# Two-layer hybrid block: gated delta rule, gated linear attention, retention, feed-forward

A Trainium2 kernel in raw Bass, and a series of changes to it. Each change is traced through the code, then its result is given.

Each compute engine runs its own program inside a `Fori` over `DEPTH` layers, and semaphores that count up across layers order the engines. Weight units are loaded as fp32 and split into high and low parts, and the tensor engine forms three products per tile of a unit, into `bank[0]` or `bank[1]` where `part` is used and into `bank[(m + 2) % 8]` in `rows`. For the delta rule, query and key tiles of `gqkv` are normalised with reciprocal norms held in `area_a`. A triangular inverse `T` is then built by `JOINS` joins over doubling block sizes, while the gated attention scores of each level are placed into `hPT` in the same `STEPS` loop. The scalar engine does the logarithms, exponentials and many of the bank copies, the vector engine further products, copies and updates, and the pool engine the masking of `G` and other elementwise work.

## The inputs

The reference program's inputs, by name, type and shape:

~~~text
x: float32 [1, 512, 1024]
positions: int32 [1, 512]
norm1_w: float32 [2, 1024]
w_in: float32 [2, 1024, 4104]
hg_lb_logits: float32 [2, 256]
gdn_conv_w: float32 [2, 4, 1536]
gdn_A_log: float32 [2, 4]
gdn_dt_bias: float32 [2, 4]
hg_norm_w: float32 [2, 64]
gdn_norm_w: float32 [2, 128]
w_out: float32 [2, 1024, 1024]
norm2_w: float32 [2, 1024]
w_up: float32 [2, 1024, 5632]
ffn_conv_w: float32 [2, 3, 5632]
ffn_conv_b: float32 [2, 5632]
w_down: float32 [2, 2816, 1024]
final_norm_w: float32 [1024]
~~~

## The kernel

This version passes the check below. Parts that the changes do not touch are left out, as marked.

~~~python
from contextlib import ExitStack
import numpy as np
import concourse.bass as bass
from concourse import mybir
F32 = mybir.dt.float32
F32R = mybir.dt.float32r
I32 = mybir.dt.int32
ACT = mybir.ActivationFunctionType
ALU = mybir.AluOpType
P = 128
D_MODEL = 1024
SEQ = 512
DEPTH = 2
C = 128
NC = SEQ // C
KT = D_MODEL // P
HEADS = 4
D_FF = 2816
FT = D_FF // P
EPS = 1e-6
COPY_UNITS, CONV_UNITS, GATE_UNITS = 10, 12, 10
IN_UNITS = COPY_UNITS + CONV_UNITS + GATE_UNITS
OUT_UNITS = KT
UP_UNITS = 2 * FT
DOWN_UNITS = FT
UNITS = IN_UNITS + OUT_UNITS + UP_UNITS + DOWN_UNITS
CONV0, GATE0 = COPY_UNITS, COPY_UNITS + CONV_UNITS
OUT0, UP0, DOWN0 = IN_UNITS, IN_UNITS + OUT_UNITS, IN_UNITS + OUT_UNITS + UP_UNITS
LEVELS = [1, 2, 4, 8, 16, 32, 64]
JOINS = 4 * (len(LEVELS) - 1)
STEPS = JOINS + 2
GROUPS = HEADS * (len(LEVELS) + 1)
RING = 4
def groups_of(step):
    first = HEADS
    return range(*(GROUPS * max(k - first, 0) // (STEPS - first) for k in (step, step + 1)))
FIRST_STEP = [k for n in range(len(LEVELS)) for k in range(STEPS) if HEADS * n in groups_of(k)]
LEVEL_AFTER = {FIRST_STEP[n - RING + 1]: n for n in range(RING, len(LEVELS))}
CONSTS = {}
# ... lines 40 to 45 left out
N_CONST = _at
PARAMS = {}
# ... lines 48 to 52 left out
N_PARAM = _at
PER_LAYER = dict(
# ... lines 55 to 73 left out
def build(nc, x_in, pos_in, const_in, par_in, lb_in, fin_in, w_in, out):
    ctx = ExitStack()
    with ctx:
        def sb(name, shape, dt=F32, where=ctx):
            return where.enter_context(nc.sbuf_tensor(name, shape, dt))
        s = {name: ctx.enter_context(nc.semaphore(name)) for name in PER_LAYER}
        per = PER_LAYER
        setup_loaded = ctx.enter_context(nc.semaphore("setup_loaded"))
        x_loaded = ctx.enter_context(nc.semaphore("x_loaded"))
        loaded = ctx.enter_context(nc.semaphore("loaded"))
        raw_loaded = [ctx.enter_context(nc.semaphore(f"raw_loaded{i}")) for i in range(2)]
        setup_dve = ctx.enter_context(nc.semaphore("setup_dve"))
        SETUP_ANGLES, SETUP_LB = 16, 18
        setup_act = ctx.enter_context(nc.semaphore("setup_act"))
        stored = ctx.enter_context(nc.semaphore("stored"))
        carrier = ctx.enter_context(nc.semaphore("carrier"))
        def apart(eng):
            eng.sem_inc(carrier)
# ... lines 92 to 112 left out
        bank = [ctx.enter_context(nc.psum_tensor(f"bank{i}", [P, 512], F32)) for i in range(8)]
# ... lines 114 to 125 left out
        def const(name, i=0, n=None):
            a, _n = CONSTS[name]
            n = _n if n is None else n
            return cst[:, a + i * n:a + (i + 1) * n]
        def param(name, i=0, n=1):
            a, _ = PARAMS[name]
            return cur[:, bass.ds(a + i * n, n)] if not isinstance(i, int) else cur[:, a + i * n:a + (i + 1) * n]
        def chunks(ap):
            return ap.rearrange("p (c i) -> p c i", c=NC)
        def per_chunk(ap):
            return ap.unsqueeze(1).broadcast_to([P, NC, C])
        def even_blocks(ap, half):
            return ap.rearrange("p (g s) -> p g s", s=2 * half)[:, :, 0:half]
        def columns(ap, odd):
            return ap.rearrange("p c (i two) -> p c i two", two=2)[:, :, :, odd:odd + 1]
        def per_token(ap):
            return ap.unsqueeze(2).broadcast_to([P, ap.shape[1], C])
        LO, HI = slice(0, C // 2), slice(C // 2, C)
# ... lines 144 to 149 left out
        G = k_out
# ... lines 151 to 158 left out
        PT = area_a[:, 0:4, :]
        k_tok, v_tok = area_a[:, 4:6, :], area_b[:, 6:8, :]
        SU = area_b[:, 8:10, :]
# ... lines 162 to 173 left out
        def hc(ap):
            return ap.rearrange("p (h c) -> p h c", h=HEADS)
# ... lines 176 to 197 left out
        def _(pool):
            tt = nc.gpsimd.tensor_tensor
            def pair_squares(L, which):
                for k in range(0, KT, 2):
                    pool.wait_ge(s["x_squared"], L * per["x_squared"] + 8 * which + k + 2)
                    tt(gqkv[:, k, :], gqkv[:, k, :], gqkv[:, k + 1, :], ALU.add).then_inc(s["squares_paired"], 1)
            def norm_lo(L, which):
                for k in range(1, KT, 2):
                    pool.wait_ge(s["h_hi_ready"], L * per["h_hi_ready"] + 8 * which + k + 1)
                    tt(h_lo[:, k, :], gqkv[:, k, :], h_hi[:, k, :].bitcast(F32),
                       ALU.subtract).then_inc(s["h_lo_odd_ready"], 1)
            with pool.Fori(0, DEPTH) as L:
# ... lines 210 to 215 left out
                def level_diff(n):
                    half = LEVELS[n]
                    X = X_ring[n % RING].rearrange("p (g s) -> p g s", s=2 * half)
                    b = hb.rearrange("p (g s) -> p g s", s=2 * half)
                    ref = b[:, :, half - 1:half].broadcast_to([P, 2 * SEQ // (2 * half), half])
                    if n >= RING:
                        pool.wait_ge(s["hg_scores"], L * per["hg_scores"] + 4 * (n - RING + 1))
                    tt(X[:, :, 0:half], ref, b[:, :, 0:half], ALU.subtract)
                    tt(X[:, :, half:], b[:, :, half:], ref, ALU.subtract).then_inc(s["level_diff"], 1)
# ... lines 225 to 229 left out
                for h in range(HEADS):
# ... lines 231 to 234 left out
                    one, smallest = per_chunk(ident), per_chunk(const("lvl", 0, C))
                    pool.wait_ge(s["g_attn_ready"], L * per["g_attn_ready"] + h + 1)
                    pool.wait_ge(s["q_in_ready"], L * per["q_in_ready"] + h + 1)
                    tt(columns(R3, 1), columns(G3, 1), columns(smallest, 1), ALU.mult).then_inc(s["g_smallest"], 1)
                    pool.wait_ge(s["g_smallest"], L * per["g_smallest"] + h + 1)
                    tt(columns(R3, 1), columns(one, 1), columns(R3, 1), ALU.subtract).then_inc(s["inv_first"], 1)
                for k in range(JOINS):
                    if k >= 2:
                        pool.wait_ge(s["gt_product"], L * per["gt_product"] + k - 1)
                    else:
                        pool.wait_ge(s["kv_turned"], L * per["kv_turned"] + 4)
                    tt(chunks(ml_ring[:, k % 2, :]), chunks(G[:, k % 4, :]), per_chunk(const("lvl", 1 + k // 4, C)),
                       ALU.mult).then_inc(s["g_level"], 1)
# ... lines 248 to 268 left out
        def _(act):
            A = nc.scalar.activation
            def split_hi(q, u):
                act.wait_ge(raw_loaded[u], 16 * q + 16)
                A(w_hi[:, u, :], raw[:, u, :], ACT.Copy).then_inc(s["hi_ready"], 1)
            def norm(L, which, meanwhile=None):
                nc.scalar.preload_act_table_set("natural_log_exp_and_others")
                for k in range(KT):
                    if which == 0:
                        act.wait_ge(s["x_after_ffn"], L * per["x_after_ffn"] + k + 1)
                    else:
                        act.wait_ge(s["x_after_mixer"], L * per["x_after_mixer"] + k + 1)
                    A(gqkv[:, k, :], x[:, k, :], ACT.Square).then_inc(s["x_squared"], 1)
                if meanwhile:
                    meanwhile()
                act.wait_ge(s["x_mean_square"], L * per["x_mean_square"] + which + 1)
                A(rstd[:, :], bank[2][:, :], ACT.Ln, bias=EPS).then_inc(s["rstd_log"], 1)
                act.wait_ge(s["rstd_log"], L * per["rstd_log"] + which + 1)
                A(rstd[:, :], rstd[:, :], ACT.Exp, scale=-0.5).then_inc(s["rstd_ready"], 1)
            def norm_hi(L, which):
                for k in range(KT):
                    act.wait_ge(s["x_normed"], L * per["x_normed"] + 8 * which + k + 1)
                    A(h_hi[:, k, :], gqkv[:, k, :], ACT.Copy).then_inc(s["h_hi_ready"], 1)
            act.wait_ge(setup_dve, SETUP_ANGLES)
            A(sin_t[:, :], sin_t[:, :], ACT.Sin).then_inc(setup_act, 1)
            A(cos_t[:, :], cos_t[:, :], ACT.Sin).then_inc(setup_act, 1)
            nc.scalar.preload_act_table_set("natural_log_exp_and_others")
            act.wait_ge(setup_dve, SETUP_LB)
            A(lbw[:, 0:4], lbw[:, 0:4], ACT.Exp).then_inc(setup_act, 1)
            with act.Fori(0, DEPTH) as L:
                def split_first():
                    for u in range(2):
                        split_hi(L * (UNITS // 2), u)
                    act.wait_ge(s["params_copied"], L * per["params_copied"] + 1)
                    A(wab[:, :, 0:8], param("w_ab", 0, KT * 8).rearrange("p (k n) -> p k n", k=KT),
                      ACT.Copy).then_inc(s["wab_hi_ready"], 1)
# ... lines 305 to 307 left out
                def copy_unit(i, u):
                    act.wait_ge(s["unit_used"], L * per["unit_used"] + 2 * i + u + 1)
                    split_hi(q0 + i + 1, u)
                    A(cp[:, 2 * i + u, :], bank[u][:, :], ACT.Copy).then_inc(s["bank_copied"], 1)
                def spread_exps(h):
                    act.wait_ge(s["b_diff_ready"], L * per["b_diff_ready"] + h + 1)
                    A(e_b[:, h, :], bank[2 + h][:, :], ACT.Exp).then_inc(s["exp_b_ready"], 1)
                    A(decay[:, h, :], decay[:, h, :], ACT.Exp).then_inc(s["decay_exp"], 1)
                copy_unit(0, 0)
                copy_unit(0, 1)
                act.wait_ge(s["gate_dve_step"], L * per["gate_dve_step"] + 2)
                A(sp, za, ACT.Abs).then_inc(s["gate_act_step"], 1)
                act.wait_ge(s["gate_act_step"], L * per["gate_act_step"] + 1)
                A(sp, sp, ACT.Exp, scale=-1.0).then_inc(s["gate_act_step"], 1)
                act.wait_ge(s["gate_act_step"], L * per["gate_act_step"] + 2)
                A(sp, sp, ACT.Ln, bias=1.0).then_inc(s["gate_act_step"], 1)
                A(e_a[:, 0:4], param("a_log", 0, 4), ACT.Exp).then_inc(s["gate_act_step"], 1)
                act.wait_ge(s["gate_dve_step"], L * per["gate_dve_step"] + 3)
                A(nb, nb, ACT.Exp).then_inc(s["gate_act_step"], 1)
                copy_unit(1, 0)
                act.wait_ge(s["gate_dve_step"], L * per["gate_dve_step"] + 8)
                A(e_tok, btok, ACT.Exp).then_inc(s["gate_act_step"], 1)
                spread_exps(0)
                spread_exps(1)
# ... lines 332 to 334 left out
                act.wait_ge(s["gate_dve_step"], L * per["gate_dve_step"] + 13)
                A(ko, dko, ACT.Exp).then_inc(s["gate_act_step"], 1)
                A(w_dec, bl, ACT.Exp).then_inc(s["gate_act_step"], 1)
                copy_unit(2, 0)
                act.wait_ge(s["hg_dve_step"], L * per["hg_dve_step"] + 1)
                A(hE, hE, ACT.Exp).then_inc(s["hg_act_step"], 1)
                act.wait_ge(s["hg_act_step"], L * per["hg_act_step"] + 1)
                A(hl, hE, ACT.Ln, bias=1.0).then_inc(s["hg_act_step"], 1)
                copy_unit(2, 1)
                act.wait_ge(s["hg_dve_step"], L * per["hg_dve_step"] + 3)
                A(hf, hs, ACT.Exp, scale=-1.0).then_inc(s["hg_act_step"], 1)
                copy_unit(3, 0)
                act.wait_ge(s["hg_dve_step"], L * per["hg_dve_step"] + 6)
                A(hk, hk, ACT.Exp).then_inc(s["hg_act_step"], 1)
                copy_unit(3, 1)
                act.wait_ge(s["hg_dve_step"], L * per["hg_dve_step"] + 9)
                A(hf, hf, ACT.Ln).then_inc(s["hg_act_step"], 1)
                copy_unit(4, 0)
                copy_unit(4, 1)
                nc.scalar.preload_act_table_set("silu_and_others")
                act.wait_ge(s["hg_dve_step"], L * per["hg_dve_step"] + 12)
                with act.Fori(0, CONV_UNITS // 2) as i:
                    for u in range(2):
                        act.wait_ge(s["unit_used"], L * per["unit_used"] + CONV0 + 2 * i + u + 1)
                        apart(act)
                        A(gqkv[:, 2 * i + u, :], bank[u][:, :], ACT.Copy,
                          scale=param("gdn_conv", (2 * i + u) * 4 + 3)).then_inc(s["conv_last_tap"], 1)
                        split_hi(q0 + CONV0 // 2 + i + 1, u)
                        act.wait_ge(s["conv_done"], L * per["conv_done"] + 2 * i + u + 1)
                        apart(act)
                        A(gqkv[:, 2 * i + u, :], gqkv[:, 2 * i + u, :], ACT.Silu).then_inc(s["qkv_silu"], 1)
                with act.Fori(0, 4) as i:
                    for u in range(2):
                        act.wait_ge(s["unit_used"], L * per["unit_used"] + GATE0 + 2 * i + u + 1)
                        split_hi(q0 + GATE0 // 2 + i + 1, u)
                        A(gate[:, 2 * i + u, :], bank[u][:, :], ACT.Silu).then_inc(s["bank_copied"], 1)
                        act.wait_ge(s["qkv_silu"], L * per["qkv_silu"] + 2 * i + u + 1)
                        apart(act)
                        A(area_a[:, bass.ds(2 * i + u, 1), :], gqkv[:, bass.ds(2 * i + u, 1), :],
                          ACT.Square).then_inc(s["l2_squared"], 1)
                def l2_rnorm(h):
                    for t in (h, 4 + h):
                        A(area_a[:, t, :], area_a[:, t, :], ACT.Ln, bias=EPS).then_inc(s["l2_log"], 1)
                    for n, t in enumerate((h, 4 + h)):
                        act.wait_ge(s["l2_log"], L * per["l2_log"] + 2 * h + n + 1)
                        A(area_a[:, t, :], area_a[:, t, :], ACT.Exp, scale=-0.5).then_inc(s["l2_rnorm"], 1)
                for u in range(2):
                    if u:
                        nc.scalar.preload_act_table_set("natural_log_exp_and_others")
                        act.wait_ge(s["l2_copied"], L * per["l2_copied"] + 8)
                        l2_rnorm(0)
                        l2_rnorm(1)
                        nc.scalar.preload_act_table_set("silu_and_others")
                    act.wait_ge(s["unit_used"], L * per["unit_used"] + GATE0 + 8 + u + 1)
                    split_hi(q0 + GATE0 // 2 + 5, u)
                    A(gate[:, 8 + u, :], bank[u][:, :], ACT.Silu).then_inc(s["bank_copied"], 1)
                nc.scalar.preload_act_table_set("natural_log_exp_and_others")
                def level_exp(n):
                    act.wait_ge(s["level_diff"], L * per["level_diff"] + n + 1)
                    A(X_ring[n % RING], X_ring[n % RING], ACT.Exp).then_inc(s["level_exp"], 1)
                l2_rnorm(2)
                l2_rnorm(3)
                level_exp(0)
                level_exp(1)
                for h in range(HEADS):
                    act.wait_ge(s["q_in_ready"], L * per["q_in_ready"] + h + 1)
                    A(columns(chunks(R[:, h, :]), 0), columns(per_chunk(ident), 0),
                      ACT.Copy).then_inc(s["inv_even_columns"], 1)
                for h in range(HEADS):
                    act.wait_ge(s["inv_first_turned"], L * per["inv_first_turned"] + h + 1)
                    A(T[:, h, :], bank[4 + h % 2][:, :], ACT.Copy).then_inc(s["inv_t_first"], 1)
                for k in range(STEPS):
                    if k < JOINS:
                        act.wait_ge(s["gt_product"], L * per["gt_product"] + k + 1)
# ... lines 409 to 423 left out
                for h in range(HEADS):
                    act.wait_ge(s["kcd_product"], L * per["kcd_product"] + h + 1)
                    A(kcd[:, h, :], bank[6 + h % 2][:, :], ACT.Copy, scale=-1.0).then_inc(s["kcd_ready"], 1)
                act.wait_ge(s["hg_dve_step"], L * per["hg_dve_step"] + 13)
                A(hk_out, hk_out, ACT.Exp).then_inc(s["hg_act_step"], 1)
                A(hq_in, hb, ACT.Exp).then_inc(s["hg_act_step"], 1)
                A(hw[:, 0:8], hbl[:, 0:8], ACT.Exp).then_inc(s["hg_act_step"], 1)
                for c in range(NC):
                    act.wait_ge(s["v_new_product"], L * per["v_new_product"] + c + 1)
# ... lines 433 to 438 left out
                def square_out(t):
                    A(sq_ring[:, t % 4, :], oT[:, t, :], ACT.Square).then_inc(s["out_squared"], 1)
                def out_rstd(t):
                    act.wait_ge(s["out_mean_square"], L * per["out_mean_square"] + t + 1)
                    A(rs_ring[t % 4], bank[t % 2][:, :], ACT.Ln, bias=EPS).then_inc(s["out_log"], 1)
                    act.wait_ge(s["out_log"], L * per["out_log"] + t + 1)
                    A(rs_ring[t % 4], rs_ring[t % 4], ACT.Exp, scale=-0.5).then_inc(s["out_rstd"], 1)
                def out_hi(t):
                    act.wait_ge(s["out_gated"], L * per["out_gated"] + t + 1)
                    A(h_hi[:, t, :], oT[:, t, :], ACT.Copy).then_inc(s["mix_hi_ready"], 1)
# ... lines 449 to 485 left out
                with act.Fori(0, FT) as i:
                    for u, dst in ((0, cg), (1, cv)):
                        act.wait_ge(s["unit_used"], L * per["unit_used"] + UP0 + 2 * i + u + 1)
                        split_hi(q0 + UP0 // 2 + i + 1, u)
                        A(dst[:, :], bank[u][:, :], ACT.Identity,
                          scale=param("ffn_conv", (2 * i + u) * 3 + 2),
                          bias=param("ffn_bias", 2 * i + u)).then_inc(s["ffn_last_tap"], 1)
                        if u == 0:
                            act.wait_ge(s["ffn_conv_done"], L * per["ffn_conv_done"] + 2 * i + 1)
# ... lines 495 to 503 left out
        def _(dve):
            tt, ts, stt = nc.vector.tensor_tensor, nc.vector.tensor_scalar, nc.vector.scalar_tensor_tensor
            def split_lo(L, k, u):
                dve.wait_ge(s["hi_ready"], L * per["hi_ready"] + k + 1)
                tt(w_lo[:, u, :], raw[:, u, :], w_hi[:, u, :].bitcast(F32),
                   ALU.subtract).then_inc(s["lo_ready"], 1)
            def norm(L, which, weight, meanwhile=None, split=True):
                if meanwhile:
                    meanwhile()
                dve.wait_ge(s["rstd_ready"], L * per["rstd_ready"] + which + 1)
                for k in range(KT):
                    stt(gqkv[:, k, :], x[:, k, :], weight(k), rstd[:, :], ALU.mult,
                        ALU.mult).then_inc(s["x_normed"], 1)
                    if k % 2 and split:
                        dve.wait_ge(s["h_hi_ready"], L * per["h_hi_ready"] + 8 * which + k)
                        tt(h_lo[:, k - 1, :], gqkv[:, k - 1, :], h_hi[:, k - 1, :].bitcast(F32),
                           ALU.subtract).then_inc(s["h_lo_even_ready"], 1)
            steps = [0]
            dve.wait_ge(setup_loaded, 48)
            def once(ins):
                ins.then_inc(setup_dve, 1)
                steps[0] += 1
                dve.wait_ge(setup_dve, steps[0])
# ... lines 527 to 532 left out
            def in_turn(ins):
                ins.then_inc(setup_dve, 1)
                steps[0] += 1
                dve.wait_ge(setup_dve, steps[0] - 1)
# ... lines 537 to 570 left out
            with dve.Fori(0, DEPTH) as L:
# ... lines 572 to 591 left out
                tt(hc(za), abc[:, :, 0:4].rearrange("p c h -> p h c"),
                   param("dt_bias", 0, 4).unsqueeze(2).broadcast_to([P, HEADS, NC]), ALU.add).then_inc(gd, 1)
                ts(hc(nb), abc[:, :, 4:8].rearrange("p c h -> p h c"), -1.0, 80.0, ALU.mult, ALU.min).then_inc(gd, 1)
                dve.wait_ge(s["gate_act_step"], L * per["gate_act_step"] + 3)
                stt(sp, za, 0.0, sp, ALU.max, ALU.add).then_inc(gd, 1)
                dve.wait_ge(s["gate_act_step"], L * per["gate_act_step"] + 4)
                dve.wait_ge(s["gate_dve_step"], L * per["gate_dve_step"] + 4)
# ... lines 599 to 602 left out
                dve.wait_ge(s["gate_dve_step"], L * per["gate_dve_step"] + 6)
                nc.vector.reciprocal(beta, nb).then_inc(gd, 1)
                split_lo(L, 4, 0)
                dve.wait_ge(s["b_token_major"], L * per["b_token_major"] + 1)
                nc.vector.tensor_copy(btok, bank[6][:, 64:80]).then_inc(gd, 1)
                dve.wait_ge(s["gate_dve_step"], L * per["gate_dve_step"] + 8)
                for h in range(HEADS):
                    dve.wait_ge(s["b_spread"], L * per["b_spread"] + h + 1)
                    nc.vector.tensor_copy(hc(bl)[:, h, :], chunks(bank[2 + h][:, :])[:, :, C - 1]).then_inc(gd, 1)
                    for c in range(NC):
                        ins = ts(decay[:, h, c * C:(c + 1) * C], bank[2 + h][:, c * C:(c + 1) * C],
# ... lines 614 to 619 left out
                dve.wait_ge(s["gate_act_step"], L * per["gate_act_step"] + 6)
                tt(be, beta, e_tok, ALU.mult).then_inc(gd, 1)
                hd = s["hg_dve_step"]
                split_lo(L, 6, 0)
# ... lines 624 to 661 left out
                with dve.Fori(0, CONV_UNITS // 2) as i:
                    for u in range(2):
                        n = 2 * i + u
                        for tap in range(1, 4):
# ... lines 666 to 670 left out
                            stt(o, bank[u][:, 0:SEQ - tap].unsqueeze(1), param("gdn_conv", n * 4 + 3 - tap), o,
                                ALU.mult, ALU.add).then_inc(s["conv_mid_taps"] if tap < 3 else s["conv_done"], 1)
                        split_lo(L, CONV0 + n + 2, u)
                with dve.Fori(0, 4) as i:
                    for u in range(2):
                        split_lo(L, GATE0 + 2 * i + 2 + u, u)
                    for u in range(2):
                        dve.wait_ge(s["l2_summed"], L * per["l2_summed"] + 2 * i + u + 1)
                        apart(dve)
                        nc.vector.tensor_copy(area_a[:, bass.ds(2 * i + u, 1), :],
                                              bank[2 + u][:, :].unsqueeze(1)).then_inc(s["l2_copied"], 1)
                split_lo(L, GATE0 + 10, 0)
                dve.wait_ge(s["decay_masked"], L * per["decay_masked"] + 4)
                for h in range(HEADS):
                    dve.wait_ge(s["beta_spread"], L * per["beta_spread"] + h + 1)
                    tt(beta_decay[:, h, :], bank[4 + h][:, :], decay[:, h, :],
                       ALU.mult).then_inc(s["beta_decay_ready"], 1)
                def norm_qk(h):
                    for n, t in enumerate((h, 4 + h)):
                        dve.wait_ge(s["l2_rnorm"], L * per["l2_rnorm"] + 2 * h + n + 1)
                        stt(gqkv[:, t, :], gqkv[:, t, :], float(P) ** -0.5 if t < 4 else 1.0, area_a[:, t, :],
                            ALU.mult, ALU.mult).then_inc(s["qk_normed"], 1)
                norm_qk(0)
                norm_qk(1)
                split_lo(L, GATE0 + 11, 1)
                dve.wait_ge(s["gate_dve_step"], L * per["gate_dve_step"] + 14)
                def level_qk(n):
                    half = LEVELS[n]
                    X, k3, q3 = (a.rearrange("p (g s) -> p g s", s=2 * half) for a in (X_ring[n % RING], hk, hq))
                    dve.wait_ge(s["level_exp"], L * per["level_exp"] + n + 1)
                    tt(X[:, :, 0:half], X[:, :, 0:half], k3[:, :, 0:half], ALU.mult)
                    tt(X[:, :, half:], X[:, :, half:], q3[:, :, half:], ALU.mult).then_inc(s["level_qk"], 1)
                def place(g):
                    n, h = g // HEADS, g % HEADS
                    mask = const("lvl", n, C) if n < len(LEVELS) else ident
                    dve.wait_ge(s["hg_scores"], L * per["hg_scores"] + g + 1)
                    if n:
                        dve.wait_ge(s["hg_scores_placed"], L * per["hg_scores_placed"] + g - HEADS + 1)
                    else:
                        dve.wait_ge(s["hg_scores_cleared"], L * per["hg_scores_cleared"] + 1)
                    apart(dve)
                    to, src, mask4 = chunks(hPT[:, h, :]), chunks(bank[6 + g % 2][:, :]), per_chunk(mask.bitcast(I32))
                    if n < len(LEVELS):
                        if n == len(LEVELS) - 1:
                            to, src, mask4 = to[LO], src[LO], mask4[LO]
                        to, src, mask4 = (a.rearrange("p c (g s) -> p c g s", s=2 * LEVELS[n])[:, :, :, LEVELS[n]:]
                                          for a in (to, src, mask4))
                    nc.vector.copy_predicated(to, mask4, src).then_inc(s["hg_scores_placed"], 1)
                for h in range(HEADS):
                    e = h % 2
                    dve.wait_ge(s["kk_qk_products"], L * per["kk_qk_products"] + h + 1)
                    dve.wait_ge(s["qk_normed"], L * per["qk_normed"] + 2 * h + 2)
                    dve.wait_ge(s["beta_decay_ready"], L * per["beta_decay_ready"] + h + 1)
                    tt(G[:, h, :], bank[e][:, :], beta_decay[:, h, :], ALU.mult).then_inc(s["kk_decayed"], 1)
                    dve.wait_ge(s["kk_decayed"], L * per["kk_decayed"] + h + 1)
                    tt(attn[:, h, :], bank[2 + e][:, :], decay[:, h, :], ALU.mult).then_inc(s["g_attn_ready"], 1)
                    if h < 2:
                        norm_qk(h + 2)
                    if h == 1:
                        for g in range(HEADS):
                            dve.wait_ge(s["kv_turned"], L * per["kv_turned"] + g + 1)
                            tt(chunks(v_b[:, g, :]), chunks(bank[4 + g][:, :]), per_token(hc(beta)[:, g, :]),
                               ALU.mult).then_inc(s["kv_turned_read"], 1)
                level_qk(0)
                for k in range(STEPS):
                    if 1 <= k < JOINS + 1:
                        dve.wait_ge(s["tgt_product"], L * per["tgt_product"] + k)
                        if k < 5:
                            dve.wait_ge(s["inv_t_first"], L * per["inv_t_first"] + k)
                        else:
                            dve.wait_ge(s["inv_t_updated"], L * per["inv_t_updated"] + k - 4)
                        half = LEVELS[1 + (k - 1) // 4]
                        rows_of = slice(0, P) if half < C // 2 else HI
                        to_join = even_blocks(T[rows_of, (k - 1) % 4, :], half)
                        tt(to_join, to_join, even_blocks(bank[2 + (k - 1) % 2][rows_of, :], half),
                           ALU.subtract).then_inc(s["inv_t_updated"], 1)
                    for g in groups_of(k):
                        place(g)
                    if k < HEADS:
                        dve.wait_ge(s["kv_turned"], L * per["kv_turned"] + 4 + k + 1)
                        tt(chunks(k_be[:, k, :]), chunks(bank[6 + k % 2][:, :]), per_token(hc(be)[:, k, :]),
                           ALU.mult).then_inc(s["kv_turned_read"], 1)
                    if k in (4, 6, 8):
                        level_qk(k // 2 - 1)
                    if k - 5 in LEVEL_AFTER:
                        level_qk(LEVEL_AFTER[k - 5])
                bc = hb.rearrange("p (c i) -> p c i", i=C)
# ... lines 758 to 791 left out
                tt(rqk[:, 3, :], rqk[:, 3, :], scratch[:, 1, :], ALU.add).then_inc(s["rot_done"], 1)
                def states(to, first_bank, w_of, summed, per_sum, done, per_done):
                    for t in range(2):
                        dve.wait_ge(summed, L * per_sum + t + 1)
                        st = to[:, t, 0:3 * P].rearrange("p (c n) -> p c n", c=3)
                        tt(st, bank[first_bank + t][:, 0:3 * P].rearrange("p (c n) -> p c n", c=3),
                           const("blocks").unsqueeze(1).broadcast_to([P, 3, P]), ALU.mult).then_inc(done, 1)
                        for c in range(1, 3):
                            dve.wait_ge(done, L * per_done + 3 * t + c)
                            stt(st[:, c, :], st[:, c - 1, :], w_of(t, c), st[:, c, :], ALU.mult,
                                ALU.add).then_inc(done, 1)
# ... lines 803 to 859 left out
        def _(pe):
            mm = nc.tensor.matmul
            def norm(L, which):
                for k in range(0, KT, 2):
                    pe.wait_ge(s["squares_paired"], L * per["squares_paired"] + 4 * which + k // 2 + 1)
                    ins = mm(bank[2][:, :], const("mean_model"), gqkv[:, k, :], start=k == 0, stop=k == KT - 2)
                ins.then_inc(s["x_mean_square"], 1)
            def three(dst, hi, lo, b_hi, b_lo, start, stop):
                mm(dst, hi, b_hi, start=start, stop=False)
                mm(dst, hi, b_lo, start=False, stop=False)
                return mm(dst, lo, b_hi, start=False, stop=stop)
            def part(u, kt):
                o = slice(kt * P, (kt + 1) * P)
                return three(bank[u][:, :], w_hi[:, u, o], w_lo[:, u, o], h_hi[:, kt, :], h_lo[:, kt, :],
                             kt == 0, kt == KT - 1)
            def unit(L, k, u):
                pe.wait_ge(s["lo_ready"], L * per["lo_ready"] + k + 1)
                for kt in range(KT):
                    ins = part(u, kt)
                ins.then_inc(s["unit_used"], 1)
            def first_unit(L, k, normed_before, gates=False):
                pe.wait_ge(s["lo_ready"], L * per["lo_ready"] + k + 1)
                if gates:
                    pe.wait_ge(s["wab_lo_ready"], L * per["wab_lo_ready"] + 1)
                for kt in range(KT):
                    if kt % 2:
                        pe.wait_ge(s["h_lo_odd_ready"], L * per["h_lo_odd_ready"] + (normed_before + kt + 1) // 2)
                    else:
                        pe.wait_ge(s["h_lo_even_ready"], L * per["h_lo_even_ready"] + (normed_before + kt) // 2 + 1)
                    if gates:
                        mm(bank[6][0:16, :], wab[:, kt, :], h_hi[:, kt, :], start=kt == 0, stop=False)
                        ab = mm(bank[6][0:16, :], wab[:, kt, :], h_lo[:, kt, :], start=False, stop=kt == KT - 1)
                    ins = part(0, kt)
                if gates:
                    ab.then_inc(s["ab_projected"], 1)
                ins.then_inc(s["unit_used"], 1)
            def rows(L, k, u, b_hi, b_lo, start, stop, last=None, over_up=False, tiles=range(KT)):
                pe.wait_ge(s["lo_ready"], L * per["lo_ready"] + k + 1)
                for m in tiles:
                    if over_up and m >= KT - 2:
                        pe.wait_ge(s["ffn_conv_done"], L * per["ffn_conv_done"] + UP_UNITS - (KT - 1 - m))
                    o = slice(m * P, (m + 1) * P)
                    ins = three(bank[(m + 2) % 8][:, :], w_hi[:, u, o], w_lo[:, u, o], b_hi, b_lo, start, stop)
                    if last and m < KT - 1:
                        ins.then_inc(last, 1)
                if KT - 1 in tiles:
                    ins.then_inc(s["unit_used"], 1)
            pe.wait_ge(loaded, 48)
            with pe.Fori(0, DEPTH) as L:
# ... lines 909 to 949 left out
                with pe.Fori(1, 4) as i:
# ... lines 951 to 953 left out
                    for u in range(2):
                        pe.wait_ge(s["l2_copied"], L * per["l2_copied"] + 2 * i + u - 1)
                        pe.wait_ge(s["l2_squared"], L * per["l2_squared"] + 2 * i + u + 1)
                        mm(bank[2 + u][:, :], const("ones"), area_a[:, bass.ds(2 * i + u, 1), :], start=True,
# ... lines 958 to 967 left out
                unit(L, GATE0 + 9, 1)
                def turn(dst, src):
                    for c in range(NC):
                        o = slice(c * C, (c + 1) * C)
                        ins = nc.tensor.transpose(dst[:, o], src[:, o], ident)
                    return ins
                pe.wait_ge(s["qkv_silu"], L * per["qkv_silu"] + 12)
                pe.wait_ge(s["beta_decay_ready"], L * per["beta_decay_ready"] + 4)
                for h in range(HEADS):
                    turn(bank[4 + h], gqkv[:, 8 + h, :]).then_inc(s["kv_turned"], 1)
                pe.wait_ge(s["bank_copied"], L * per["bank_copied"] + COPY_UNITS + GATE_UNITS)
                pe.wait_ge(s["l2_copied"], L * per["l2_copied"] + 8)
                for h in range(HEADS):
                    e = h % 2
                    pe.wait_ge(s["qk_normed"], L * per["qk_normed"] + 2 * h + 2)
                    if h >= 2:
                        pe.wait_ge(s["g_attn_ready"], L * per["g_attn_ready"] + h - 1)
                    for c in range(NC):
                        o = slice(c * C, (c + 1) * C)
                        mm(bank[2 + e][:, o], gqkv[:, 4 + h, o], gqkv[:, h, o], start=True, stop=True)
                        ins = mm(bank[e][:, o], gqkv[:, 4 + h, o], gqkv[:, 4 + h, o], start=True, stop=True)
                    ins.then_inc(s["kk_qk_products"], 1)
                for h in range(2):
                    pe.wait_ge(s["kv_turned_read"], L * per["kv_turned_read"] + h + 3)
                    turn(bank[6 + h], gqkv[:, 4 + h, :]).then_inc(s["kv_turned"], 1)
                for h in range(HEADS):
                    pe.wait_ge(s["g_attn_ready"], L * per["g_attn_ready"] + min(h + 3, 4))
                    pe.wait_ge(s["inv_first"], L * per["inv_first"] + h + 1)
                    pe.wait_ge(s["inv_even_columns"], L * per["inv_even_columns"] + h + 1)
                    if h >= 2:
                        pe.wait_ge(s["inv_t_first"], L * per["inv_t_first"] + h - 1)
                    turn(bank[4 + h % 2], R[:, h, :]).then_inc(s["inv_first_turned"], 1)
                def join_p(k):
                    h = k % 4
                    pe.wait_ge(s["g_level"], L * per["g_level"] + k + 1)
                    if k < 4:
                        pe.wait_ge(s["inv_t_first"], L * per["inv_t_first"] + h + 1)
                    else:
                        pe.wait_ge(s["inv_t_updated"], L * per["inv_t_updated"] + k - 3)
                    if k >= 2:
                        pe.wait_ge(s["gt_copied"], L * per["gt_copied"] + k - 1)
                    if k >= JOINS - HEADS:
                        apart(pe)
                    for c in range(NC):
                        o = slice(c * C, (c + 1) * C)
                        lo, hi = slice(c * C, c * C + C // 2), slice(c * C + C // 2, c * C + C)
                        if k < JOINS - HEADS:
                            ins = mm(bank[k % 2][:, o], ml_ring[:, k % 2, o], T[:, h, o], start=True, stop=True)
                        else:
                            ins = mm(bank[k % 2][HI, lo], ml_ring[LO, k % 2, hi], T[LO, h, lo], start=True, stop=True)
                    ins.then_inc(s["gt_product"], 1)
                def join_tp(k):
                    h = k % 4
                    pe.wait_ge(s["gt_copied"], L * per["gt_copied"] + k + 1)
                    if k >= 4:
                        pe.wait_ge(s["inv_r_updated"], L * per["inv_r_updated"] + k - 3)
                    if k >= 2:
                        pe.wait_ge(s["inv_t_updated"], L * per["inv_t_updated"] + k - 1)
                    if k >= JOINS - HEADS:
                        apart(pe)
                    for c in range(NC):
                        o = slice(c * C, (c + 1) * C)
                        lo, hi = slice(c * C, c * C + C // 2), slice(c * C + C // 2, c * C + C)
                        if k < JOINS - HEADS:
                            ins = mm(bank[2 + k % 2][:, o], R[:, h, o], p_ring[:, k % 2, o], start=True, stop=True)
                        else:
                            ins = mm(bank[2 + k % 2][HI, lo], R[HI, h, hi], p_ring[HI, k % 2, lo],
                                     start=True, stop=True)
                    ins.then_inc(s["tgt_product"], 1)
                def join_x(k):
                    pe.wait_ge(s["inv_t_updated"], L * per["inv_t_updated"] + k + 1)
                    if k >= 2:
                        pe.wait_ge(s["inv_r_updated"], L * per["inv_r_updated"] + k - 1)
                    else:
                        pe.wait_ge(s["inv_t_first"], L * per["inv_t_first"] + 4)
                    turn(bank[4 + k % 2], T[:, k % 4, :]).then_inc(s["inv_turned"], 1)
                def scores(g):
# ... lines 1045 to 1051 left out
                    X = X_ring[n % RING]
# ... lines 1053 to 1063 left out
                for k in range(STEPS):
                    if k in (2, 3):
                        pe.wait_ge(s["kv_turned_read"], L * per["kv_turned_read"] + 4 + k - 1)
                        turn(bank[6 + k % 2], gqkv[:, 4 + k, :]).then_inc(s["kv_turned"], 1)
                    if k == 4:
                        pe.wait_ge(s["kv_turned_read"], L * per["kv_turned_read"] + 8)
                    if k < JOINS:
                        join_p(k)
# ... lines 1072 to 1075 left out
                    for g in groups_of(k):
                        scores(g)
                pe.wait_ge(s["inv_t_updated"], L * per["inv_t_updated"] + JOINS)
                pe.wait_ge(s["inv_r_updated"], L * per["inv_r_updated"] + JOINS)
                for h in range(HEADS):
                    turn(bank[2 + h], gqkv[:, 4 + h, :]).then_inc(s["k_turned_again"], 1)
                pe.wait_ge(s["hg_scores_placed"], L * per["hg_scores_placed"] + GROUPS)
                for h in range(HEADS):
# ... lines 1084 to 1124 left out
                def sums(first_bank, k_of, v_of, done):
                    for t in range(2):
                        for c in range(NC - 1):
                            o = slice(c * C, (c + 1) * C)
                            ins = mm(bank[first_bank + t][:, c * P:(c + 1) * P], k_of[:, t, o], v_of[:, t, o],
                                     start=True, stop=True)
                        ins.then_inc(done, 1)
# ... lines 1132 to 1145 left out
                def ret_scores(h):
                    r = slice(64 * (h % 2), 64 * (h % 2) + 64)
                    for c in range(NC):
                        o = slice(c * C, (c + 1) * C)
                        ins = mm(bank[h % 2][:, o], rk[r, h // 2, o], rq[r, h // 2, o], start=True, stop=True)
                    ins.then_inc(s["ret_scores"], 1)
# ... lines 1152 to 1164 left out
                def mean_square(t):
                    pe.wait_ge(s["out_squared"], L * per["out_squared"] + t + 1)
                    if t >= 2:
                        pe.wait_ge(s["out_log"], L * per["out_log"] + t - 1)
                    mm(bank[t % 2][:, :], const("mean128" if t < 4 else "mean64"), sq_ring[:, t % 4, :], start=True,
                       stop=True).then_inc(s["out_mean_square"], 1)
# ... lines 1171 to 1225 left out
def constants():
# ... lines 1227 to 1229 left out
    def put(name, a):
        at, n = CONSTS[name]
        col[:, at:at + n] = np.asarray(a, f8).reshape(P, n)
# ... lines 1233 to 1261 left out
    put("inv_freq", np.tile(inv, 4)[:, None])
    return col
def kernel(**inputs):
# ... lines 1265 to 1267 left out
    def tiles(v):
        return v.reshape(-1, P).T
# ... lines 1270 to 1274 left out
    for layer in range(DEPTH):
# ... lines 1276 to 1287 left out
        hgn = np.tile(a["hg_norm_w"][layer], 2)[:, None]
# ... lines 1289 to 1303 left out
    args = [nc.dram_tensor(k, v.shape, mybir.dt.from_np(v.dtype), kind="ExternalInput").ap()
            for k, v in arrays.items()]
    args.append(nc.dram_tensor("out_t", (P, KT, SEQ), F32, kind="ExternalOutput").ap())
# ... lines 1307 to 1310 left out
~~~

## The check

Each version is built for the chip and then run in the instruction-level simulator with its race detector on. The run must end, and the outputs must be finite and agree with the reference within bounds. A version can fail by a data race (a PSUM bank conflict among them), a semaphore race, a deadlock, NaN or inf, wrong values, a read of memory that it has not written, or a refusal by the build. The simulator fills memory that was never written with NaN and refuses most reads of bytes that still belong to an earlier tile.

## Change 1, to the kernel above

~~~diff
--- before.py
+++ after.py
@@ -392,8 +392,13 @@
                 def level_exp(n):
                     act.wait_ge(s["level_diff"], L * per["level_diff"] + n + 1)
                     A(X_ring[n % RING], X_ring[n % RING], ACT.Exp).then_inc(s["level_exp"], 1)
-                l2_rnorm(2)
-                l2_rnorm(3)
+                act.wait_ge(s["l2_copied"], L * per["l2_copied"] + 8)
+                for h in range(HEADS):
+                    for t in (h, 4 + h):
+                        A(area_a[:, t, :], area_a[:, t, :], ACT.Ln, bias=EPS).then_inc(s["l2_log"], 1)
+                    for n, t in enumerate((h, 4 + h)):
+                        act.wait_ge(s["l2_log"], L * per["l2_log"] + 2 * h + n + 1)
+                        A(area_a[:, t, :], area_a[:, t, :], ACT.Exp, scale=-0.5).then_inc(s["l2_rnorm"], 1)
                 level_exp(0)
                 level_exp(1)
                 for h in range(HEADS):
~~~

The change replaces `l2_rnorm(2)` and `l2_rnorm(3)` with a wait on `l2_copied` and an inline loop over all `HEADS`, leaving the calls in the gate loop. Two things are to be checked: whether each tile of `area_a` goes through `Ln` and `Exp` exactly once per layer, and whether the increments of `l2_log` and `l2_rnorm` per layer match the counts their waits assume.

`l2_rnorm(0)` and `l2_rnorm(1)` still run under `if u:` in the gate loop and treat tiles 0, 4, 1 and 5 of `area_a`. The new loop over `HEADS` treats tiles 0 to 7. Four tiles therefore pass through `Ln` and `Exp` twice, the second time on finished reciprocal norms.

`l2_log` and `l2_rnorm` each rise by 4 + 8 = 12 per layer, while the index `2 * h + n + 1` ends at 8. In the first layer the new loop's wait for `l2_log` 1 is met by the old increments and holds nothing back.

On the vector engine `norm_qk(0)` reads `area_a[:, 0, :]` once `l2_rnorm` is 1, which the gate loop's `Exp` supplies. The new loop's first `Ln` overwrites that tile. Its wait, `l2_copied` + 8, is met by the eighth `tensor_copy`, which is issued ahead of `split_lo(L, GATE0 + 10, 0)`, four `beta_decay` products and `norm_qk(0)`. That wait does not reach the read, so the scalar engine's write races with it before the twice-treated norms can show as wrong values.

Verdict: it fails with a data race.

Result: the version failed with a data race.

~~~text
RaceCondition: Single-core race (core 0)
WRITE(area_a) without proper synchronization with prior op READ(area_a) which is DVE instruction #176, but this WRITE is only synchronized with DVE instructions through #170.
Prior Instruction I-1935 : DVE TensorScalarPtr wait:S[l2_rnorm]>=R[DVE_tmp_1932] out=[dt.float32@gqkv_set:[[6144, 128], [1, 512]]] in=[dt.float32@gqkv_set:[[6144, 128], [1, 512]], 0.08838834764831845, dt.float32@area_a_set:[[6144, 128], [1, 512]]] op0=AluOpType.mult reverse0=False op1=AluOpType.mult reverse1=False apply_transpose=False is_tensor_scalar_addr=False is_scalar_tensor_tensor=True is_tensor_tensor_scan=False negate_second_output=False  update:S[qk_normed]++1
[cut]
~~~

## Change 2, to the kernel above

~~~diff
--- before.py
+++ after.py
@@ -716,21 +716,20 @@
                         to, src, mask4 = (a.rearrange("p c (g s) -> p c g s", s=2 * LEVELS[n])[:, :, :, LEVELS[n]:]
                                           for a in (to, src, mask4))
                     nc.vector.copy_predicated(to, mask4, src).then_inc(s["hg_scores_placed"], 1)
-                for h in range(HEADS):
-                    e = h % 2
-                    dve.wait_ge(s["kk_qk_products"], L * per["kk_qk_products"] + h + 1)
-                    dve.wait_ge(s["qk_normed"], L * per["qk_normed"] + 2 * h + 2)
-                    dve.wait_ge(s["beta_decay_ready"], L * per["beta_decay_ready"] + h + 1)
-                    tt(G[:, h, :], bank[e][:, :], beta_decay[:, h, :], ALU.mult).then_inc(s["kk_decayed"], 1)
-                    dve.wait_ge(s["kk_decayed"], L * per["kk_decayed"] + h + 1)
-                    tt(attn[:, h, :], bank[2 + e][:, :], decay[:, h, :], ALU.mult).then_inc(s["g_attn_ready"], 1)
-                    if h < 2:
-                        norm_qk(h + 2)
-                    if h == 1:
-                        for g in range(HEADS):
-                            dve.wait_ge(s["kv_turned"], L * per["kv_turned"] + g + 1)
-                            tt(chunks(v_b[:, g, :]), chunks(bank[4 + g][:, :]), per_token(hc(beta)[:, g, :]),
-                               ALU.mult).then_inc(s["kv_turned_read"], 1)
+                for h in range(HEADS + 1):
+                    if h < HEADS:
+                        for n, t in enumerate((h, 4 + h)):
+                            dve.wait_ge(s["l2_rnorm"], L * per["l2_rnorm"] + 2 * h + n + 1)
+                            stt(gqkv[:, t, :], gqkv[:, t, :], float(P) ** -0.5 if t < 4 else 1.0, area_a[:, t, :],
+                                ALU.mult, ALU.mult).then_inc(s["qk_normed"], 1)
+                    if h:
+                        g, e = h - 1, (h - 1) % 2
+                        dve.wait_ge(s["kk_qk_products"], L * per["kk_qk_products"] + g + 1)
+                        dve.wait_ge(s["qk_normed"], L * per["qk_normed"] + 2 * g + 2)
+                        dve.wait_ge(s["beta_decay_ready"], L * per["beta_decay_ready"] + g + 1)
+                        tt(G[:, g, :], bank[e][:, :], beta_decay[:, g, :], ALU.mult).then_inc(s["kk_decayed"], 1)
+                        dve.wait_ge(s["kk_decayed"], L * per["kk_decayed"] + g + 1)
+                        tt(attn[:, g, :], bank[2 + e][:, :], decay[:, g, :], ALU.mult).then_inc(s["g_attn_ready"], 1)
                 level_qk(0)
                 for k in range(STEPS):
                     if 1 <= k < JOINS + 1:
~~~

The change rewrites the vector engine's head loop to normalise head `h` before decaying head `h - 1`, without the `norm_qk` calls and `v_b` products it held. Two things are to be checked: whether each query and key tile of `gqkv` is normalised exactly once per layer, and whether `v_b` is written and `kv_turned_read` reaches every count the tensor engine awaits.

`norm_qk(0)` and `norm_qk(1)` are still called ahead of `split_lo(L, GATE0 + 11, 1)`. The new loop normalises heads 0 to 3 itself, so tiles 0, 4, 1 and 5 of `gqkv` are scaled twice and `qk_normed` rises by 12. At `h` = 0 the new `stt` reads `gqkv[:, 0, :]`, which `norm_qk(0)` wrote on the same engine. Its own wait is `l2_rnorm` 1, a scalar-engine count that was met before `norm_qk(0)` wrote; no `qk_normed` wait stands between the two. The Trainium skill's VectorE page says the pipeline drain does not make such a read safe. Other vector instructions lie between, which that page measured as removing the stale read, but the double scaling would be wrong on a chip too.

The diff also deletes the four `v_b` products and their `kv_turned_read` increments. The tensor engine then waits for 3 before its fifth turn, while the first `k_be` product, which would give 1, waits for `kv_turned` 5 with only 4 given. That circle would deadlock, but the vector engine meets the unordered `gqkv` read first, ahead of `STEPS`.

Verdict: it fails with a data race.

Result: the version failed with a data race.

~~~text
RaceCondition: Single-core race (core 0)
READ(gqkv) without proper synchronization with prior op WRITE(gqkv) which is DVE instruction #176, but this READ is only synchronized with DVE instructions through #170.
Prior Instruction I-1922 : DVE TensorScalarPtr wait:S[l2_rnorm]>=R[DVE_tmp_1919] out=[dt.float32@gqkv_set:[[6144, 128], [1, 512]]] in=[dt.float32@gqkv_set:[[6144, 128], [1, 512]], 0.08838834764831845, dt.float32@area_a_set:[[6144, 128], [1, 512]]] op0=AluOpType.mult reverse0=False op1=AluOpType.mult reverse1=False apply_transpose=False is_tensor_scalar_addr=False is_scalar_tensor_tensor=True is_tensor_tensor_scan=False negate_second_output=False  update:S[qk_normed]++1
[cut]
~~~

## Change 3, to the kernel above

This one passes the check and is taken as given; some later changes start from it.

~~~diff
--- before.py
+++ after.py
@@ -372,19 +372,7 @@
                         apart(act)
                         A(area_a[:, bass.ds(2 * i + u, 1), :], gqkv[:, bass.ds(2 * i + u, 1), :],
                           ACT.Square).then_inc(s["l2_squared"], 1)
-                def l2_rnorm(h):
-                    for t in (h, 4 + h):
-                        A(area_a[:, t, :], area_a[:, t, :], ACT.Ln, bias=EPS).then_inc(s["l2_log"], 1)
-                    for n, t in enumerate((h, 4 + h)):
-                        act.wait_ge(s["l2_log"], L * per["l2_log"] + 2 * h + n + 1)
-                        A(area_a[:, t, :], area_a[:, t, :], ACT.Exp, scale=-0.5).then_inc(s["l2_rnorm"], 1)
                 for u in range(2):
-                    if u:
-                        nc.scalar.preload_act_table_set("natural_log_exp_and_others")
-                        act.wait_ge(s["l2_copied"], L * per["l2_copied"] + 8)
-                        l2_rnorm(0)
-                        l2_rnorm(1)
-                        nc.scalar.preload_act_table_set("silu_and_others")
                     act.wait_ge(s["unit_used"], L * per["unit_used"] + GATE0 + 8 + u + 1)
                     split_hi(q0 + GATE0 // 2 + 5, u)
                     A(gate[:, 8 + u, :], bank[u][:, :], ACT.Silu).then_inc(s["bank_copied"], 1)
@@ -392,8 +380,13 @@
                 def level_exp(n):
                     act.wait_ge(s["level_diff"], L * per["level_diff"] + n + 1)
                     A(X_ring[n % RING], X_ring[n % RING], ACT.Exp).then_inc(s["level_exp"], 1)
-                l2_rnorm(2)
-                l2_rnorm(3)
+                act.wait_ge(s["l2_copied"], L * per["l2_copied"] + 8)
+                for h in range(HEADS):
+                    for t in (h, 4 + h):
+                        A(area_a[:, t, :], area_a[:, t, :], ACT.Ln, bias=EPS).then_inc(s["l2_log"], 1)
+                    for n, t in enumerate((h, 4 + h)):
+                        act.wait_ge(s["l2_log"], L * per["l2_log"] + 2 * h + n + 1)
+                        A(area_a[:, t, :], area_a[:, t, :], ACT.Exp, scale=-0.5).then_inc(s["l2_rnorm"], 1)
                 level_exp(0)
                 level_exp(1)
                 for h in range(HEADS):
@@ -685,15 +678,12 @@
                     dve.wait_ge(s["beta_spread"], L * per["beta_spread"] + h + 1)
                     tt(beta_decay[:, h, :], bank[4 + h][:, :], decay[:, h, :],
                        ALU.mult).then_inc(s["beta_decay_ready"], 1)
-                def norm_qk(h):
-                    for n, t in enumerate((h, 4 + h)):
-                        dve.wait_ge(s["l2_rnorm"], L * per["l2_rnorm"] + 2 * h + n + 1)
-                        stt(gqkv[:, t, :], gqkv[:, t, :], float(P) ** -0.5 if t < 4 else 1.0, area_a[:, t, :],
-                            ALU.mult, ALU.mult).then_inc(s["qk_normed"], 1)
-                norm_qk(0)
-                norm_qk(1)
                 split_lo(L, GATE0 + 11, 1)
                 dve.wait_ge(s["gate_dve_step"], L * per["gate_dve_step"] + 14)
+                for h in range(HEADS):
+                    dve.wait_ge(s["kv_turned"], L * per["kv_turned"] + h + 1)
+                    tt(chunks(v_b[:, h, :]), chunks(bank[4 + h][:, :]), per_token(hc(beta)[:, h, :]),
+                       ALU.mult).then_inc(s["kv_turned_read"], 1)
                 def level_qk(n):
                     half = LEVELS[n]
                     X, k3, q3 = (a.rearrange("p (g s) -> p g s", s=2 * half) for a in (X_ring[n % RING], hk, hq))
@@ -716,21 +706,20 @@
                         to, src, mask4 = (a.rearrange("p c (g s) -> p c g s", s=2 * LEVELS[n])[:, :, :, LEVELS[n]:]
                                           for a in (to, src, mask4))
                     nc.vector.copy_predicated(to, mask4, src).then_inc(s["hg_scores_placed"], 1)
-                for h in range(HEADS):
-                    e = h % 2
-                    dve.wait_ge(s["kk_qk_products"], L * per["kk_qk_products"] + h + 1)
-                    dve.wait_ge(s["qk_normed"], L * per["qk_normed"] + 2 * h + 2)
-                    dve.wait_ge(s["beta_decay_ready"], L * per["beta_decay_ready"] + h + 1)
-                    tt(G[:, h, :], bank[e][:, :], beta_decay[:, h, :], ALU.mult).then_inc(s["kk_decayed"], 1)
-                    dve.wait_ge(s["kk_decayed"], L * per["kk_decayed"] + h + 1)
-                    tt(attn[:, h, :], bank[2 + e][:, :], decay[:, h, :], ALU.mult).then_inc(s["g_attn_ready"], 1)
-                    if h < 2:
-                        norm_qk(h + 2)
-                    if h == 1:
-                        for g in range(HEADS):
-                            dve.wait_ge(s["kv_turned"], L * per["kv_turned"] + g + 1)
-                            tt(chunks(v_b[:, g, :]), chunks(bank[4 + g][:, :]), per_token(hc(beta)[:, g, :]),
-                               ALU.mult).then_inc(s["kv_turned_read"], 1)
+                for h in range(HEADS + 1):
+                    if h < HEADS:
+                        for n, t in enumerate((h, 4 + h)):
+                            dve.wait_ge(s["l2_rnorm"], L * per["l2_rnorm"] + 2 * h + n + 1)
+                            stt(gqkv[:, t, :], gqkv[:, t, :], float(P) ** -0.5 if t < 4 else 1.0, area_a[:, t, :],
+                                ALU.mult, ALU.mult).then_inc(s["qk_normed"], 1)
+                    if h:
+                        g, e = h - 1, (h - 1) % 2
+                        dve.wait_ge(s["kk_qk_products"], L * per["kk_qk_products"] + g + 1)
+                        dve.wait_ge(s["qk_normed"], L * per["qk_normed"] + 2 * g + 2)
+                        dve.wait_ge(s["beta_decay_ready"], L * per["beta_decay_ready"] + g + 1)
+                        tt(G[:, g, :], bank[e][:, :], beta_decay[:, g, :], ALU.mult).then_inc(s["kk_decayed"], 1)
+                        dve.wait_ge(s["kk_decayed"], L * per["kk_decayed"] + g + 1)
+                        tt(attn[:, g, :], bank[2 + e][:, :], decay[:, g, :], ALU.mult).then_inc(s["g_attn_ready"], 1)
                 level_qk(0)
                 for k in range(STEPS):
                     if 1 <= k < JOINS + 1:
@@ -988,7 +977,6 @@
                         ins = mm(bank[e][:, o], gqkv[:, 4 + h, o], gqkv[:, 4 + h, o], start=True, stop=True)
                     ins.then_inc(s["kk_qk_products"], 1)
                 for h in range(2):
-                    pe.wait_ge(s["kv_turned_read"], L * per["kv_turned_read"] + h + 3)
                     turn(bank[6 + h], gqkv[:, 4 + h, :]).then_inc(s["kv_turned"], 1)
                 for h in range(HEADS):
                     pe.wait_ge(s["g_attn_ready"], L * per["g_attn_ready"] + min(h + 3, 4))
~~~

## Change 4, to the kernel above

~~~diff
--- before.py
+++ after.py
@@ -988,7 +988,6 @@
                         ins = mm(bank[e][:, o], gqkv[:, 4 + h, o], gqkv[:, 4 + h, o], start=True, stop=True)
                     ins.then_inc(s["kk_qk_products"], 1)
                 for h in range(2):
-                    pe.wait_ge(s["kv_turned_read"], L * per["kv_turned_read"] + h + 3)
                     turn(bank[6 + h], gqkv[:, 4 + h, :]).then_inc(s["kv_turned"], 1)
                 for h in range(HEADS):
                     pe.wait_ge(s["g_attn_ready"], L * per["g_attn_ready"] + min(h + 3, 4))
~~~

The change removes the tensor engine's wait on `kv_turned_read` before the first two key tiles are turned into `bank[6]` and `bank[7]`. Two things are to be checked: whether the remaining waits place those `turn` calls after the `v_b` products have read both banks, and whether the `kv_turned_read` waits in the `STEPS` loop still guard the next two turns.

The `v_b` products stand in the vector engine's iteration `h == 1`, after `norm_qk(3)`; `g` = 2 reads `bank[6]` and `g` = 3 reads `bank[7]`. The tensor engine's last waits before the two turns belong to its own `h` = 3: `qk_normed` 8 and `g_attn_ready` 2. The value 8 is given by the last `stt` of `norm_qk(3)`, and `g_attn_ready` 2 comes earlier still. Both counts can be reached before the first `v_b` product has started.

In the `STEPS` loop, `k` = 2 and 3 wait for `kv_turned_read` 5 and 6. After four `v_b` increments these are the `k_be` products 0 and 1, which read `bank[6]` and `bank[7]`, so the later two turns stay guarded.

The first two turns do not. `turn(bank[6], gqkv[:, 4, :])` can write while the `g` = 2 product reads the same bank on all four quadrants. By the Trainium skill's PSUM page the hardware does not arbitrate such a pair; it raises a collision. Value data not yet read would also be replaced by key data. `bank[7]` is equally exposed, one turn later.

Verdict: it fails with a data race.

Result: the version failed with a data race.

~~~text
PsumBankConflict: PSUM bank conflict (core 0): PE WRITE(bank6) and the earlier DVE READ(bank6) both use PSUM bank 6, partitions 0-31, and nothing orders them: the earlier instruction is DVE instruction #191 and engine PE is only synchronized with DVE instructions through #188. Two engines may not access one 2048-byte PSUM bank within the same 32-partition quadrant at the same time, reads included and whether or not their bytes overlap (here partitions 0-127 on DVE and 0-127 on PE): the bank is one single-ported RAM per partition and the hardware does not arbitrate. On trn2 the NEFF runs to completion and NRT reports TRAINIUM_NC_ERROR_TYPE_PSUM_COLLISION (NRT_EXEC_COMPLETED_WITH_ERR, code 1004), a colliding read can return corrupted data and a colliding Activation or DVE write is mostly dropped; measured for every pairing of a PE write, an Activation read or write and a DVE read or write in one block, clean across quadrants and across banks. Order the two with a semaphore wait, or put them on different banks. (neuron-cc's scheduler fences such pairs, in a pass concourse does not run; Tile serializes the accesses to each PSUM bank.)
[cut]
~~~

## Change 5, on top of change 3

~~~diff
--- before.py
+++ after.py
@@ -874,7 +874,7 @@
                     if kt % 2:
                         pe.wait_ge(s["h_lo_odd_ready"], L * per["h_lo_odd_ready"] + (normed_before + kt + 1) // 2)
                     else:
-                        pe.wait_ge(s["h_lo_even_ready"], L * per["h_lo_even_ready"] + (normed_before + kt) // 2 + 1)
+                        pe.wait_ge(s["h_lo_even_ready"], L * per["h_lo_even_ready"] + normed_before // 2 + kt // 2 + 1)
                     if gates:
                         mm(bank[6][0:16, :], wab[:, kt, :], h_hi[:, kt, :], start=kt == 0, stop=False)
                         ab = mm(bank[6][0:16, :], wab[:, kt, :], h_lo[:, kt, :], start=False, stop=kt == KT - 1)
@@ -994,15 +994,9 @@
                         pe.wait_ge(s["inv_t_updated"], L * per["inv_t_updated"] + k - 3)
                     if k >= 2:
                         pe.wait_ge(s["gt_copied"], L * per["gt_copied"] + k - 1)
-                    if k >= JOINS - HEADS:
-                        apart(pe)
                     for c in range(NC):
                         o = slice(c * C, (c + 1) * C)
-                        lo, hi = slice(c * C, c * C + C // 2), slice(c * C + C // 2, c * C + C)
-                        if k < JOINS - HEADS:
-                            ins = mm(bank[k % 2][:, o], ml_ring[:, k % 2, o], T[:, h, o], start=True, stop=True)
-                        else:
-                            ins = mm(bank[k % 2][HI, lo], ml_ring[LO, k % 2, hi], T[LO, h, lo], start=True, stop=True)
+                        ins = mm(bank[k % 2][:, o], ml_ring[:, k % 2, o], T[:, h, o], start=True, stop=True)
                     ins.then_inc(s["gt_product"], 1)
                 def join_tp(k):
                     h = k % 4
~~~

The change regroups the `h_lo_even_ready` count in `first_unit` and makes `join_p` use full-size products at the last level, without `apart(pe)`. Two things are to be checked: whether the regrouped count equals the former one for every even `kt`, and whether the full products leave the same values in `bank[k % 2][HI, lo]` and overwrite nothing still needed.

The `else` branch in `first_unit` runs for `kt` 0, 2, 4 and 6. Half of an even `kt` is a whole number, so `(normed_before + kt) // 2` equals `normed_before // 2 + kt // 2` whether `normed_before` is odd or even. Each wait keeps its count.

The last level is `k` 20 to 23 with half 64. The full product adds to `bank[k % 2][HI, lo]` only `ml_ring[HI, k % 2, hi]` times `T[HI, h, lo]`. The existing update subtracts the joined block from `T[HI, h, lo]`, which gives the block-triangular inverse only if that block is zero beforehand; the added terms are therefore zero. They are finite, since levels 1 to 5 already send all of `G`, masked, through full products.

`gt_copied` + `k - 1` covers the copy of join `k - 2`, the previous product in the same bank, and of `p_ring` the last level's `join_tp` reads only `p_ring[HI, k % 2, lo]`. The `g_level` and `inv_t_updated` waits cover whole tiles of `ml_ring` and `T`. Joins 4 to 19 issue this same matmul under the same waits without `apart(pe)`.

Verdict: it passes the check.

Result: the version passed the check.

## Change 6, on top of change 3

~~~diff
--- before.py
+++ after.py
@@ -701,8 +701,6 @@
                     apart(dve)
                     to, src, mask4 = chunks(hPT[:, h, :]), chunks(bank[6 + g % 2][:, :]), per_chunk(mask.bitcast(I32))
                     if n < len(LEVELS):
-                        if n == len(LEVELS) - 1:
-                            to, src, mask4 = to[LO], src[LO], mask4[LO]
                         to, src, mask4 = (a.rearrange("p c (g s) -> p c g s", s=2 * LEVELS[n])[:, :, :, LEVELS[n]:]
                                           for a in (to, src, mask4))
                     nc.vector.copy_predicated(to, mask4, src).then_inc(s["hg_scores_placed"], 1)
@@ -729,9 +727,8 @@
                         else:
                             dve.wait_ge(s["inv_t_updated"], L * per["inv_t_updated"] + k - 4)
                         half = LEVELS[1 + (k - 1) // 4]
-                        rows_of = slice(0, P) if half < C // 2 else HI
-                        to_join = even_blocks(T[rows_of, (k - 1) % 4, :], half)
-                        tt(to_join, to_join, even_blocks(bank[2 + (k - 1) % 2][rows_of, :], half),
+                        to_join = even_blocks(T[:, (k - 1) % 4, :], half)
+                        tt(to_join, to_join, even_blocks(bank[2 + (k - 1) % 2][:, :], half),
                            ALU.subtract).then_inc(s["inv_t_updated"], 1)
                     for g in groups_of(k):
                         place(g)
~~~

The change drops the last level's row restrictions, so `place` and the update of `T` cover all partitions. Two things are to be checked: whether the last `lvl` mask is zero in the `HI` rows, so that `hPT` keeps its values there, and whether the `LO` rows read from `bank[2 + (k - 1) % 2]` hold zeros when subtracted from `T`.

For levels 0 to 5 `place` already copies all 128 rows and leaves the choice to the mask. The values of the last `lvl` mask are not printed, and the outcome does not need them.

At steps 21 to 24 the vector engine applies joins 20 to 23 with half 64, so `even_blocks` takes columns 0 to 63 of each chunk, now over all rows. `join_tp` for these joins writes only `bank[2 + k % 2][HI, lo]`. The `LO` rows keep what the full products of joins 18 and 19 left in `bank[2]` and `bank[3]`; by the Trainium skill's PSUM page `start=True` clears status bits, not data, and only in quadrants it writes.

Joins 18 and 19 are level 5, half 32, heads 2 and 3. Their products hold, at rows 32 to 63 and columns 0 to 31 of a chunk, the coupling of two 32-token blocks, not zeros. Heads 0 and 1 thus lose the coupling of heads 2 and 3, and heads 2 and 3 lose their own a second time. `tgt_product` orders every read, so no race arises; `T` is simply wrong in all four heads.

Verdict: it gives wrong values.

Result: the version gave wrong values.

~~~text
output 0 (1, 512, 1024): relative error 5.349e-02 (under 2e-2 is asked for); farthest at (0, 318, 727): 4.227468013763428 for 2.6204428672790527
~~~
